# A change to a kernel

A Trainium2 kernel in Tile. Each change is traced through the code before it is run; then its result is given, and at the end why.

## The inputs

From the reference program:

~~~python
D_MODEL = 1024
BATCH = 1
SEQ = 512
DEPTH = 1
HEAD_DIM = 64
MEM_LEN = 256
GRID_W = 64
NA_HEADS = D_MODEL // (2 * HEAD_DIM)
NA_WIN_ROWS = 8
NA_WIN_COLS = 16
DIL_PAIRS = ((128, 1), (512, 4), (2048, 16))
DIL_GROUPS = len(DIL_PAIRS)
DIL_HEADS_PER_GROUP = D_MODEL // (4 * HEAD_DIM)
DIL_HEADS = DIL_GROUPS * DIL_HEADS_PER_GROUP
DIL_BLOCK = 128
MEM_HEADS = 4
T5_BUCKETS = 32
T5_MAX_DIST = 1024
N_GROUPS = 4
EXPERTS_PER_GROUP = 8
N_EXPERTS = N_GROUPS * EXPERTS_PER_GROUP
TOP_K = 2
D_EXPERT = D_MODEL // 2
MOE_BLOCK = 256
EPS = 1e-6
NEG_INF = -1e30
NA_W = NA_HEADS * HEAD_DIM
DIL_W = DIL_HEADS * HEAD_DIM
DIL_OUT_W = DIL_HEADS_PER_GROUP * HEAD_DIM
MEM_W = MEM_HEADS * HEAD_DIM
IN_COLS = 3 * NA_W + 3 * DIL_W + MEM_W
MIX_W = NA_W + DIL_OUT_W + MEM_W
IN_SPLITS = (NA_W, 2 * NA_W, 3 * NA_W, 3 * NA_W + DIL_W, 3 * NA_W + 2 * DIL_W, 3 * NA_W + 3 * DIL_W)
kernel_name = 'hybrid_natten_dilated_memory_hmoe_encoder'
_drawn_inputs = setup_inputs
def setup_inputs(seed: int = 0) -> dict:
    key = jax.random.key(seed)
    ks = jax.random.split(key, 18)
    f32 = jnp.float32
    def nrm(k, shape, sc):
        return jax.random.normal(k, shape, f32) * sc
    L = DEPTH
    return {
        'x': nrm(ks[0], (BATCH, SEQ, D_MODEL), 1.0),
        'mem': nrm(ks[1], (BATCH, MEM_LEN, D_MODEL), 1.0),
        'g_mix': 1.0 + nrm(ks[2], (L, D_MODEL), 0.02),
        'w_in': nrm(ks[3], (L, D_MODEL, IN_COLS), D_MODEL ** -0.5),
        'qk_gain': 1.0 + nrm(ks[4], (L, 3, 2, HEAD_DIM), 0.02),
        'na_rpb': nrm(ks[5], (L, NA_HEADS, 2 * NA_WIN_ROWS - 1, 2 * NA_WIN_COLS - 1), 0.1),
        't5_table': nrm(ks[6], (T5_BUCKETS, DIL_HEADS), 0.1),
        'g_mem': 1.0 + nrm(ks[7], (L, D_MODEL), 0.02),
        'w_mem_kv': nrm(ks[8], (L, D_MODEL, 2 * MEM_W), D_MODEL ** -0.5),
        'w_out': nrm(ks[9], (L, MIX_W, D_MODEL), MIX_W ** -0.5),
        'g_ffn': 1.0 + nrm(ks[10], (L, D_MODEL), 0.02),
        'w_r1': nrm(ks[11], (L, D_MODEL, N_GROUPS), D_MODEL ** -0.5),
        'b_r1': nrm(ks[12], (L, N_GROUPS), 0.01),
        'w_r2': nrm(ks[13], (L, D_MODEL, N_EXPERTS), D_MODEL ** -0.5),
        'b_r2': nrm(ks[14], (L, N_EXPERTS), 0.01),
        'w1': nrm(ks[15], (L, N_EXPERTS, D_MODEL, D_EXPERT), D_MODEL ** -0.5),
        'w3': nrm(ks[16], (L, N_EXPERTS, D_MODEL, D_EXPERT), D_MODEL ** -0.5),
        'w2': nrm(ks[17], (L, N_EXPERTS, D_EXPERT, D_MODEL), D_EXPERT ** -0.5),
    }
def setup_inputs(seed=0):
    import zlib
    import numpy as np
    out = dict(_drawn_inputs(seed))
    spreads = {}
    factors = {'g_mix': 3.76,
     'qk_gain': 4.464,
     'na_rpb': 2.933,
     't5_table': 3.163,
     'g_mem': 8.0,
     'b_r1': 23.648,
     'b_r2': 31.448,
     'g_ffn': 8.0}
    for name, (base, spread) in spreads.items():
        noise = np.random.default_rng([zlib.crc32(name.encode()), seed]).standard_normal(out[name].shape)
        drawn = base * np.exp(spread * noise) if base else spread * noise
        out[name] = jnp.asarray(drawn.astype(out[name].dtype))
    for name, factor in factors.items():
        out[name] = (out[name] * factor).astype(out[name].dtype)
    return out
~~~

## The kernel

This version passes the check below. Parts that the changes do not touch are left out, as marked.

~~~python
import math
from contextlib import ExitStack
import numpy as np
import concourse.bass as bass
import concourse.tile as tile
from concourse import mybir
from concourse.act_sets import SETS
from concourse.masks import make_identity
from concourse._compat import with_exitstack
F32 = mybir.dt.float32
F32R = mybir.dt.float32r
BF16 = mybir.dt.bfloat16
# ... lines 13 to 19 left out
P = 128
S = 512
D = 1024
KT = D // P
# ... lines 24 to 37 left out
def tile_encoder(ctx: ExitStack, tc, x, mem, g_mix, g_mem, g_ffk, w_in, w_kv, w_out, gains,
                 na_tab, dil_tab, w_r, b_r, w1, w3, w2, out):
    nc = tc.nc
    V = nc.vector
# ... lines 42 to 52 left out
    gx = cst.tile([P, KT], F32, name="gx")
    gm = cst.tile([P, KT], F32, name="gm")
    gfk = cst.tile([P, 2, KT], F32, name="gfk")
# ... lines 56 to 72 left out
    r2 = att_stack.enter_context(tc.tile_pool(name="r2", bufs=1, side="right"))
    wr = r2.tile([P, KT, 36], F32, name="wr")
    br = r2.tile([P, 36], F32, name="br")
    ps_stack = ExitStack()
    ps = ps_stack.enter_context(tc.tile_pool(name="ps", bufs=1, space=PS))
    def bank(tag, bufs, name):
        return ps.tile([P, 512], F32, name=name, tag=tag, bufs=bufs)
# ... lines 80 to 106 left out
    def phase():
        for g in sorted(active, key=lambda g: urgency.get(g, 5)):
# ... lines 109 to 124 left out
    def rstd_ops(st):
        return [
            ("V", 0.07, lambda: V.tensor_scalar(st[:, 1], st[:, 0], 1.0 / D, EPS, op0=ALU.mult, op1=ALU.add)),
            ("A", 0.1, lambda: nc.scalar.activation(st[:, 2], st[:, 1], AF.Ln)),
            ("A", 0.1, lambda: nc.scalar.activation(st[:, 2], st[:, 2], AF.Exp, scale=-0.5)),
            ("V", 0.07, lambda: V.tensor_mul(st[:, 3], st[:, 2], st[:, 2])),
            ("V", 0.07, lambda: V.tensor_mul(st[:, 3], st[:, 3], st[:, 1])),
            ("V", 0.07, lambda: V.tensor_scalar(st[:, 3], st[:, 3], -0.5, 1.5, op0=ALU.mult, op1=ALU.add)),
            ("V", 0.07, lambda: V.tensor_mul(st[:, 3], st[:, 3], st[:, 2])),
# ... lines 134 to 142 left out
    slots = [2 * NW - (8 * NG + 16) % (2 * NW)]
# ... lines 144 to 150 left out
    def halves(src, dst, eng=None):
        nc.scalar.activation(dst[0], src, AF.Copy)
# ... lines 153 to 155 left out
    class Group:
# ... lines 157 to 163 left out
        def load(self, parts=1):
            self.raw = granule("g", "wc").rearrange("p a (b c) -> p (a b) c", c=2 * P)
            src = self.src[:, self.col:self.col + 2 * P].rearrange("(k p) c -> p k c", p=P)
            for i in range(0, KT, KT // parts):
                ks = slice(i, i + KT // parts)
# ... lines 169 to 179 left out
        def products(self, a):
            if not self.dims:
                p = bank("pj", 2, "pj")
                for n, tok in enumerate(self.tokens(a)):
                    for k in range(KT):
                        amid.pop((a, k), lambda: None)()
                        th, tl = self.rows["h"][k][:, tok], self.rows["l"][k][:, tok]
                        o = p[0:th.shape[1], n * 2 * P:(n + 1) * 2 * P]
                        nc.tensor.matmul(o, th, self.hi[k], start=(k == 0), stop=False)
                        nc.tensor.matmul(o, th, self.lo[k], start=False, stop=False)
                        nc.tensor.matmul(o, tl, self.hi[k], start=False, stop=(k == KT - 1))
# ... lines 191 to 194 left out
            for k in range(4 * half, 4 * half + 4):
                h, l = self.hi[k][:, b * P:(b + 1) * P], self.lo[k][:, b * P:(b + 1) * P]
                th, tl = self.rows["h"][k], self.rows["l"][k]
                nc.tensor.matmul(self.p, h, th, start=(k == 0), stop=False)
                nc.tensor.matmul(self.p, h, tl, start=False, stop=False)
                nc.tensor.matmul(self.p, l, th, start=False, stop=(k == KT - 1))
# ... lines 201 to 219 left out
    def qk_post(g, a, p, gi, order, rot, fac, dst):
# ... lines 221 to 223 left out
        sq = r2.tile([P, 2 * P], F32, name="sq", tag="sq", bufs=1)
        raw = r2.tile([P, 4, 64], F32, name="raw", tag="raw", bufs=4)
        w = r2.tile([P, 3, 4], F32, name="rw", tag="rw", bufs=5)
        nc.scalar.activation(sq, p[:, 0:2 * P], AF.Square)
        nc.scalar.activation(raw.rearrange("p h d -> p (h d)"), p[:, 0:2 * P], AF.Copy)
# ... lines 229 to 231 left out
        V.tensor_scalar(w[:, 0], w[:, 0], rr(a), EPS, op0=ALU.mult, op1=ALU.add)
# ... lines 233 to 235 left out
        nc.scalar.activation(w[:, 1], w[:, 1], AF.Exp, scale=-0.5)
# ... lines 237 to 240 left out
        V.tensor_scalar(w[:, 2], w[:, 2], -0.5, 1.5, op0=ALU.mult, op1=ALU.add)
        V.scalar_tensor_tensor(w[:, 2], w[:, 2], r(a), w[:, 1], op0=ALU.mult, op1=ALU.mult)
        V.tensor_tensor(raw, raw, w[:, 2].unsqueeze(2).to_broadcast([P, 4, 64]), op=ALU.mult)
# ... lines 244 to 249 left out
        for hp in range(2):
            for d, s in places(dst[:, hp], q[:, hp * P:(hp + 1) * P], a, order, rot):
                nc.scalar.activation(d, s, AF.Copy, scale=gn[:, gi:gi + 1])
        g.left -= 1
    def v_post(g, a, p, fac, dst):
        yield
        yield 1
        nc.scalar.activation(dst, p[:, 0:2 * P], AF.Copy, scale=fac(a))
        g.left -= 1
    def v_edge(g, p):
        yield
        yield 1
        nc.scalar.activation(box_v["d"][0:64, 0, 0:256], p[0:64, 0:256], AF.Copy, scale=fac[0:64, 0, 0, 0:1])
        nc.scalar.activation(box_v["e"][0:64], p[0:64, 256:512].rearrange("p (h d) -> p h d", h=2), AF.Copy,
                             scale=fac[0:64, 2, 0, 0:1])
        g.left -= 1
    def v_turn(g, b, p, order, fac, dst):
# ... lines 267 to 269 left out
        if order == "cls":
            nc.scalar.activation(vt.rearrange("p (j s) -> p s j", j=4), by_tok(p), AF.Copy)
        else:
            d, s = by_col(vt), by_row(p)
            nc.scalar.activation(d[:, :, 8:64], s[:, :, 0:56], AF.Copy)
            nc.scalar.activation(d[:, :, 0:8], s[:, :, 56:64], AF.Copy)
# ... lines 276 to 283 left out
        V.tensor_tensor(dst, q.rearrange("p (i c) -> p i c", c=P),
                        fac.unsqueeze(2).to_broadcast([P, 4, P]), op=ALU.mult)
# ... lines 286 to 293 left out
    def softmax(lg, bias, lo, hi, pr, st, fill=True):
# ... lines 295 to 315 left out
    def evict_p(q, cs):
        m = len(cs)
        sv = r2.tile([P, 4, P], F32, name="pTs", tag="pT", bufs=2)[:, 0:2 * m].rearrange("p (j c) q -> p j c q", c=m)
# ... lines 319 to 332 left out
    live = [0]
# ... lines 334 to 337 left out
    def ptile(name):
        live[0] += 1
        return r2.tile([P, 2, 256], F32, name=name, tag="pr", bufs=NPR)
    NPR = 4
# ... lines 342 to 347 left out
    def mix_store(k, src, a=None):
# ... lines 349 to 356 left out
        nc.scalar.activation(h, src, AF.Copy)
        V.tensor_sub(l, src, h)
    def unit(g, place, a, qT, kT, ks, bias, lo, hi, v, vready, after, last, then=None):
# ... lines 360 to 362 left out
        pr = ptile("pr")
        st = r2.tile([P, 2, 4], F32, name="st", tag="st", bufs=6)
# ... lines 365 to 428 left out
    def dil_merge(hp, box):
        stt = dil[hp, "st"]
        yield
        cl = r2.tile([P, 4, 2, 2, 2], F32, name="cl", tag="nat", bufs=2)
        nat = r2.tile([P, 4, 2, 2, 2], F32, name="nat", tag="nat", bufs=2)
# ... lines 434 to 452 left out
        w = r2.tile([P, 6, 4, 2], F32, name="mrg", tag="mrg", bufs=2)
# ... lines 454 to 467 left out
        al = r2.tile([P, 4, 4], F32, name="al", tag="al", bufs=1)
# ... lines 469 to 484 left out
        acl = r2.tile([P, 4, 2, 2], F32, name="acl", tag="acl", bufs=2)
        V.tensor_copy(acl.rearrange("p j g h -> p (j g h)"), q[:, 0:16])
        box.append((w, acl))
    def dil_pv(hp, g, i, box, turn_of, vready):
# ... lines 489 to 525 left out
        if i == 3 and g == 1:
            tmp = r3.tile([P, 512], F32, name="dtmp", tag="dtmp", bufs=1)
            nc.scalar.activation(by_tok(tmp).rearrange("p s j -> p j s"), acc.rearrange("p (j s) -> p j s", j=4), AF.Copy)
# ... lines 529 to 542 left out
    mT = {c: [mT2[c][k // 2][:, k % 2, :] for k in range(KT)] for c in "hl"}
# ... lines 544 to 595 left out
    def room():
        return live[0] < NPR
# ... lines 598 to 607 left out
    for hp in range(2):
        dil[hp, "st"] = r2.tile([P, 4, 3, 2, 4], F32, name="dst", tag="dst", bufs=2)
# ... lines 610 to 623 left out
    def na_prefetch(n):
        if n < len(na_order) and n not in nab:
            hp, a = na_order[n]
            lo, hi = NA_KEYS[a]
            if not nab:
                box_v["b"] = rk.tile([P, 2, 2, 256], F32, name="nab", tag="G")
# ... lines 630 to 645 left out
    st = r2.tile([P, 4, 4], F32, name="rst", tag="rst", bufs=2)
    def rows_turn(a):
        q = [bank(f"lg{j}", 1, "rT") if a % 2 else pt("rT") for j in range(2)]
        for k in range(KT):
            nc.tensor.transpose(q[k // 4][:, k % 4 * P:(k % 4 + 1) * P], x_sb[:, a, k * P:(k + 1) * P], ident)
        return q
    def rows_split(a, q, *others):
        others = list(others) + [lambda: None] * 4
        ts = []
        for j in range(2):
            t = r2.tile([P, 2, 256], F32, name="rt", tag="pr", bufs=NPR).rearrange("p a (b c) -> p (a b) c", c=P)
            V.tensor_tensor(t, q[j].rearrange("p (b c) -> p b c", c=P), gx[:, 4 * j:4 * j + 4].unsqueeze(2).to_broadcast([P, 4, P]),
                            op=ALU.mult)
            ts.append(t)
        hl = [[hTg[p][j][:, :, a * P:(a + 1) * P] for p in "hl"] for j in range(2)]
        for j in range(2):
            nc.scalar.activation(hl[j][0], ts[j], AF.Copy)
# ... lines 663 to 666 left out
    def rows_squares(a):
        junk = r2.tile([P, D], BF16, name="junk", tag="pT", bufs=2)
        if a >= 2:
            V.tensor_tensor_reduce(junk, x_sb[:, a], x_sb[:, a], 1.0, 0.0, ALU.mult, ALU.add, st[:, 0, a:a + 1])
# ... lines 671 to 701 left out
    def factor(n):
        V.scalar_tensor_tensor(fac[:, n, 1], fac[:, n, 0], 1.0 / 64, fac[:, n, 0], op0=ALU.mult, op1=ALU.mult)
    mem_sb = granule("m", "mem_sb")
    ms = [[mem_sb[:, 2 * a + f] for f in range(2)] for a in range(2)]
    def mem_rows():
# ... lines 707 to 710 left out
        sm = r2.tile([P, 4, 4], F32, name="rst", tag="rst", bufs=2)
        for a in range(2):
            for f in range(2):
                junk = r2.tile([P, 512], BF16, name="junk", tag="pT", bufs=2)
                nc.scalar.activation(junk, ms[a][f], AF.Square, accum_out=sm[:, 0, 2 * f + a:2 * f + a + 1])
        for k in range(0, KT, 2):
# ... lines 717 to 724 left out
            for j in range(2):
                s = q[:, j * M:(j + 1) * M]
                nc.scalar.activation(mT["h"][k + j], s, AF.Copy, scale=gm[:, k + j:k + j + 1])
                V.scalar_tensor_tensor(mT["l"][k + j], s, gm[:, k + j:k + j + 1], mT["h"][k + j], op0=ALU.mult, op1=ALU.subtract)
            if k == 2:
                V.tensor_add(sm[:, 0, 0:2], sm[:, 0, 0:2], sm[:, 0, 2:4])
                V.tensor_copy(fac[:, 4, 0, 0:2], rstd_end(sm[:, :, 0:2]))
                V.scalar_tensor_tensor(fac[:, 4, 1, 0:2], fac[:, 4, 0, 0:2], 1.0 / 64, fac[:, 4, 0, 0:2], op0=ALU.mult, op1=ALU.mult)
    def consts_late():
# ... lines 734 to 741 left out
        V.tensor_tensor(wr, wr, gfk[:, 1].unsqueeze(2).to_broadcast([P, KT, 36]), op=ALU.mult)
# ... lines 743 to 786 left out
    def load_w(count=1):
        for _ in range(count):
# ... lines 789 to 800 left out
            if w == 1 and pr == NPAIR - 1 and q == 1:
                for k in (0, 2) if h else ():
                    for i in range(2):
                        nc.sync.dma_start(wt[pr, w, q, i][:, k:k + 2], w3[pr + 16 * i].rearrange("(p k) c -> p k c", k=KT)[:, 4 + k:6 + k, :])
            elif w < 2:
                nc.sync.dma_start(t, (w1, w3)[w][e].rearrange("(p k) c -> p k c", k=KT)[:, 4 * q:4 * q + 4, :])
# ... lines 807 to 855 left out
    x1 = xtile("x1")
    for a in range(4):
        nc.scalar.dma_start(x1[:, a], x_rows(x, a))
# ... lines 859 to 868 left out
    lg = r2.tile([P, 4, 36], F32, name="lgt")
# ... lines 870 to 876 left out
    at = small("at", [P, 4, 16])
    nc.gpsimd.iota(iota, pattern=[[1, P]], base=1, channel_multiplier=0, allow_small_or_imprecise_dtypes=True)
    nc.gpsimd.iota(places_, pattern=[[FAR, 2], [1, CAP]], base=1, channel_multiplier=0, allow_small_or_imprecise_dtypes=True)
    nc.gpsimd.iota(eid, pattern=[[1, NE]], base=0, channel_multiplier=0, allow_small_or_imprecise_dtypes=True)
    nc.gpsimd.memset(half[:, 0:16], 0.0)
    nc.gpsimd.memset(half[:, 16:32], FAR / P)
    nc.gpsimd.iota(pos1, pattern=[[P, 4]], base=1, channel_multiplier=1, allow_small_or_imprecise_dtypes=True)
    nc.gpsimd.iota(down, pattern=[[-1, 4]], base=4, channel_multiplier=0, allow_small_or_imprecise_dtypes=True)
    nc.gpsimd.memset(ones, 1.0)
    nc.gpsimd.memset(onef, 1.0)
    V.tensor_scalar(upper, iota, pos1[:, 0:1], None, op0=ALU.is_ge)
    def G_tile():
        return rk.tile([P, 4, 2, P], F32R, name="G", tag="G")
    th, tl, Gs, first_x = [None] * 4, [None] * 4, [], []
    class Task:
        def __init__(self, eng, dur, fn, deps):
            self.block = block[0]
            self.eng, self.dur, self.fn, self.deps, self.users = eng, dur, fn, [d for d in deps if d], []
            for d in self.deps:
                d.users.append(self)
            self.start, self.way = None, None
    tasks, block = [], [0]
    def task(eng, dur, fn, *deps):
        tasks.append(Task(eng, dur, fn, deps))
        return tasks[-1]
    def run_tasks():
        LAT = {"P": 0.15, "V": 0.13, "A": 0.2, "G": 0.15}
        def way(t):
            if t.way is None:
                t.way = t.dur + max([way(u) + (LAT[t.eng] if u.eng == t.eng != "P" else 0.2 if u.eng != t.eng else 0) for u in t.users], default=0)
            return t.way
        free, end, order, left = dict.fromkeys(LAT, 0.0), {}, [], list(tasks)
        for t in tasks:
            way(t)
        while left:
            best = None
            for t in left:
                if all(d in end for d in t.deps):
                    at = max([free[t.eng]] + [end[d] + (0 if d.eng == t.eng == "P" else LAT[d.eng] if d.eng == t.eng else 0.2) for d in t.deps])
                    key = (at, -t.way - LEAD * (3 - t.block))
                    if best is None or key < best[0]:
                        best = (key, t, at)
            _, t, at = best
            t.start, end[t] = at, at + t.dur
            free[t.eng] = at + t.dur
            left.remove(t)
            order.append(t)
        for t in order:
            t.fn()
    wop_order = ((0, 1), (0, 0), (1, 1), (2, 1), (3, 1), (1, 0), (2, 0), (3, 0))
    NF = 3
    FIRST, LISTED = wop_order[:NF], wop_order[NF:]
    LEAD = 1.0
    def route():
        x_done, sq_done, lgt_done, free_lg, tb_done, pt_free, rl_done, mb_done, wop_prev, f_done = {}, {}, {}, {}, {}, [], {}, {}, [], {}
        parts, last_p, x_got = {}, [], {}
        def add_x(a, n, p):
            sl = x1[:, a, n * 512:(n + 1) * 512]
            V.tensor_add(sl, sl, p)
        def square(a, n):
            junk = r3.tile([P, 512], BF16, name="junk", tag="dtmp", bufs=1)
            nc.scalar.activation(junk, x1[:, a, n * 512:(n + 1) * 512], AF.Square, accum_out=sqs[:, a, n:n + 1])
        def rows(a):
            st = {}
            def turn_x(n):
                st["q", n] = bank("pt", NPT, "tTp")
                for k in range(4):
                    c = n * 512 + k * P
                    nc.tensor.transpose(st["q", n][:, k * P:(k + 1) * P], x1[:, a, c:c + P], ident)
            def copy(n):
                if "tT" not in st:
                    st["tT"] = r3.tile([P, 2, 512], F32, name="tT", tag=("qTm", "kvm")[a % 2])
                nc.scalar.activation(st["tT"][:, n], st["q", n], AF.Copy)
            def logits_x(n):
                if n == 1:
                    st["l"] = bank(f"lg{a % 2}", 1, "rl")
                for k in range(4):
                    nc.tensor.matmul(st["l"][:, 0:36], st["tT"][:, n, k * P:(k + 1) * P], wr[:, 4 * n + k, :],
                                     start=(n == 1 and k == 0), stop=(n == 0 and k == 3))
            rl = None
            for n in (1, 0):
# ... lines 958 to 964 stand in the diff
            w = [task("V", 0.07, lambda: V.tensor_add(s[:, 0], sqs[:, a, 0:1], sqs[:, a, 1:2]), sq_done.get((a, 0)), sq_done.get((a, 1)))]
            for eng, dur, f in rstd_ops(s):
                w.append(task(eng, dur, f, w[-1]))
            r_done = w[-1]
            lgt = task("V", 0.17, lambda: V.scalar_tensor_tensor(lg[:, a], st["l"][:, 0:36], r, br, op0=ALU.mult, op1=ALU.add), rl, r_done)
            def high():
                if a < 3:
                    th[a], tl[a] = [qk_tile("th", F32R).rearrange("p a b -> p (a b)") for _ in range(2)]
                else:
                    t = big.tile([P, 4, 512], F32R, name="th3", tag="va")
# ... lines 975 to 991 stand in the diff
            def temp(*shape):
                n = used[0]
                used[0] += math.prod(shape)
                s = slice(n, used[0])
                return lambda: st["scr"][:, s].rearrange("p (k e) -> p k e", k=shape[0]) if len(shape) == 2 else st["scr"][:, s]
            d4, bias, ge, mm, d, fm, ps_, ix = temp(4), temp(4), temp(4), temp(16), temp(NE), temp(NE), temp(2), temp(2)
            C, Cg, best, where = temp(2, 16), temp(2, 16), temp(8), temp(8)
            G4, FL, o, g = lg[:, a, 0:4], lg[:, a, 4:36], O[:, :, a], gt[:, :, a]
            def m(i):
                return mm()[:, i:i + 1]
            def v(dur, fn, *deps):
                return task("V", dur, fn, *deps)
            def first():
                st["scr"] = r2.tile([P, 4, 64], F32, name="scr", tag="raw", bufs=4).rearrange("p h d -> p (h d)")
                V.tensor_reduce(m(0), G4, axis=AX.X, op=ALU.max)
            t0 = v(0.07, first, lgt)
            t = v(0.15, lambda: V.scalar_tensor_tensor(d4(), G4, m(0), down, op0=ALU.is_equal, op1=ALU.mult), t0)
            t = v(0.1, lambda: V.tensor_reduce(m(1), d4(), axis=AX.X, op=ALU.max), t)
            t = v(0.07, lambda: V.tensor_scalar(bias(), d4(), m(1), NEG, op0=ALU.not_equal, op1=ALU.mult), t)
            t = v(0.11, lambda: V.tensor_tensor(fm().rearrange("p (g e) -> p g e", g=4), FL.rearrange("p (g e) -> p g e", g=4),
                                                bias().unsqueeze(2).to_broadcast([P, 4, 8]), op=ALU.add), t)
            best_ = v(0.1, lambda: V.max(best(), fm()), t)
            t = v(0.15, lambda: V.max_index(where().bitcast(U32), best(), fm()), best_)
            t = v(0.07, lambda: V.tensor_copy(ix(), where()[:, 0:2].bitcast(U32)), t)
            o0, o1 = [v(0.14, lambda k=k: V.tensor_scalar(o[:, k], eid, ix()[:, k:k + 1], None, op0=ALU.is_equal), t) for k in range(2)]
            def rank_mm():
                st["q"] = bank(f"lg{a % 2}", 1, "rk")[:, 0:NE]
                nc.tensor.matmul(st["q"], ones, half, start=True, stop=False)
                for b in range(a):
                    nc.tensor.matmul(st["q"], ones, mb[:, b], start=False, stop=False)
                for k in range(2):
                    nc.tensor.matmul(st["q"], upper, o[:, k], start=False, stop=(k == 1))
            rk_ = task("P", 0.15, rank_mm, lgt, o0, o1, *[mb_done[b] for b in range(a)])
            mb_done[a] = v(0.1, lambda: V.tensor_add(mb[:, a], o[:, 0], o[:, 1]), o0, o1)
            t = v(0.14, lambda: V.tensor_mul(d(), mb[:, a], st["q"]), mb_done[a], rk_)
            t = v(0.1, lambda: V.tensor_add(at[:, a], d()[:, 0:16], d()[:, 16:32]), t)
            for j in range(2):
                def slots(j=j):
                    if not Gs:
                        Gs.append(G_tile())
                    V.tensor_scalar(Gs[0][:, a, j], places_, at[:, a, j:j + 1], None, op0=ALU.is_equal)
                G_last.append(v(0.2, slots, t))
            ge_ = v(0.07, lambda: V.tensor_scalar(ge(), G4, m(0), None, op0=ALU.subtract), t0)
            ge_ = task("A", 0.2, lambda: nc.scalar.activation(ge(), ge(), AF.Exp, accum_out=m(8)), ge_)
            e_ = v(0.07, lambda: V.tensor_sub(m(6), best()[:, 1:2], best()[:, 0:1]), best_)
            e_ = task("A", 0.1, lambda: nc.scalar.activation(m(6), m(6), AF.Exp), e_)
            g0 = v(0.1, lambda: V.tensor_scalar(g[:, 0:1], m(6), 1.0, m(8), op0=ALU.add, op1=ALU.mult), e_, ge_)
            g0 = v(0.07, lambda: V.reciprocal(g[:, 0:1], g[:, 0:1]), g0)
            g1 = v(0.07, lambda: V.tensor_mul(g[:, 1:2], g[:, 0:1], m(6)), g0)
            E, eng, slow = (V, "V", 1) if a in ON_DVE else (nc.gpsimd, "G", 2)
            def e(dur, fn, *deps):
                return task(eng, dur * slow, fn, *deps)
            c_ = e(0.1, lambda: E.tensor_add(C(), o[:, :, 0:16], o[:, :, 16:32]), o0, o1)
            def v0():
                t = (r3, r2)[a // 2].tile([P, S], F32R, name="val", tag=("vt", "pT")[a // 2], bufs=2)
                st["A"], st["v"] = t[:, 0:256].rearrange("p (k s) -> p k s", k=2), t[:, 256:352].rearrange("p (k v e) -> p k v e", k=2, v=3)
                E.tensor_scalar(st["v"][:, :, 0], C(), pos1[:, a:a + 1], None, op0=ALU.mult)
            v_ = e(0.17, v0, c_)
            vg = e(0.1, lambda: E.tensor_mul(Cg(), C(), g.unsqueeze(2).to_broadcast([P, 2, 16])), c_, g1)
            v1 = e(0.08, lambda: E.tensor_copy(st["v"][:, :, 1], Cg()), vg, v_)
            v2 = e(0.1, lambda: E.tensor_sub(st["v"][:, :, 2], Cg(), st["v"][:, :, 1]), v1)
# ... lines 1053 to 1059 stand in the diff
                    first_x.append(bank("pj", 2, "xq"))
                for k in (2 * i, 2 * i + 1):
                    for n, t in enumerate((th[a], tl[a])):
                        nc.tensor.matmul(first_x[i][:, (k % 2) * 256:(k % 2) * 256 + 256], t[:, k * P:(k + 1) * P], Gs[0][:, a],
# ... lines 1064 to 1070 stand in the diff
                    tb[0] = bank("pv", 1, "tb")
                for k in range(2):
                    nc.tensor.matmul(tb[0][:, 0:48], st["A"][:, k], st["v"][:, k].rearrange("p v e -> p (v e)"),
                                     start=(a == 0 and k == 0), stop=(a == 3 and k == 1))
            tb_done[a] = task("P", 0.1, table, A_[1], A_[0], v2, tb_done.get(a - 1))
        for a, n in LISTED:
            block[0] = a
            def mm(a=a, n=n):
                wo_products(a, n, (0, 1, 2, 3))
                parts[a, n] = pos[n]
            p = task("P", 2.57, mm, *wop_prev[-2:-1], *last_p)
            last_p[:] = [p]
            x_done[a, n] = task("V", 0.6, lambda a=a, n=n: add_x(a, n, parts[a, n]), p)
            wop_prev.append(x_done[a, n])
            sq_done[a, n] = task("A", 0.62, lambda a=a, n=n: square(a, n), x_done[a, n])
        G_last = []
        for a in range(4):
            block[0] = a
            rows(a)
        task("P", 3.0, lambda: None, x_got[3, 1])
        run_tasks()
    ON_DVE = (3,)
    tab = small("tab", [P, 32])
    slot = small("slot", [P, 4, 16])
    gate = small("gate", [P, 16])
    tb = [None]
    def wo_post(a, n, p, last):
        yield 6
        sl = x1[:, a, n * 512:(n + 1) * 512]
        V.tensor_add(sl, sl, p)
        if last:
            junk = r3.tile([P, 512], BF16, name="junk", tag="dtmp", bufs=1)
            nc.scalar.activation(junk, sl, AF.Square, accum_out=sqs[:, a, n:n + 1])
    pos = {}
    def wo_products(a, n, ks):
        p = pos[n] = bank("pj", 2, "wop")
        for k in ks:
            h, l = wo_parts[n, k]
            mh, ml = [t[:, k] for t in mixb[a]] if k < 4 else (mixh[k][:, a * P:(a + 1) * P], mixl[k][:, a * P:(a + 1) * P])
            nc.tensor.matmul(p, mh, h, start=(k == ks[0]), stop=False)
            nc.tensor.matmul(p, mh, l, start=False, stop=False)
            nc.tensor.matmul(p, ml, h, start=False, stop=(k == ks[-1]))
    def ready(ks):
        return lambda: all(mixh[k] for k in ks)
    for n in range(2):
        for a in range(4):
            def products():
                wo_products(a, n, (4, 5, 6, 7))
                join(wo_post(a, n, pos[n], False))
            def before():
                for w, k in (((1, 4 + a),), ((0, a), (1, a)))[n]:
                    wo_split(w, k)
                if a == 3 and n == 0:
                    load_wo(1, 0)
                if a == 0 and n == 1:
                    load_w()
                if a == 3 and n == 1:
                    load_w(4)
            until(ready((4, 5, 6, 7)))
            step(products, before)
    for a, n in FIRST:
        def products():
            wo_products(a, n, (0, 1, 2, 3))
            join(wo_post(a, n, pos[n], True))
        until(lambda: a in done_last)
        step(products)
    until(lambda: not active)
    assert not soft_q and not out_q
    route()
    load_w(2)
    keep.close()
    moe = ExitStack()
    ring_ = moe.enter_context(tc.tile_pool(name="ringd", bufs=1, reuse_waits="tile"))
    for kind in "dejk":
        rings[kind] = ring_
        ring_.tile([P, 4, 512], F32, name="place", tag="ring" + kind)
    load_w(4)
    att_stack.close()
    wk_ = moe.enter_context(tc.tile_pool(name="wk", bufs=1, side="right", reuse_waits="tile"))
    rings["v"] = rings["w"] = wk_
    for tag, n, bufs in (("xT", 2, 6), ("u", 2, 1), ("uT", 2, 1), ("ringw", 8, 1), ("ringv", 8, 1)):
        for _ in range(bufs):
            wk_.tile([P, n * 256], F32, name="place", tag=tag, bufs=bufs)
    def scale_x(q, k0):
        xT = wk_.tile([P, 2, 2 * P], F32, name="xT", tag="xT", bufs=6)
        V.tensor_tensor(xT, q, gfk[:, 0, k0:k0 + 2].unsqueeze(2).to_broadcast([P, 2, 2 * P]), op=ALU.mult)
        return xT
    xT = [scale_x(q.rearrange("p (k s) -> p k s", k=2), 2 * i) for i, q in enumerate(first_x)]
    for a in range(4):
        V.tensor_scalar(slot[:, a], tb[0][:, 0:16], float(a * P), None, op0=ALU.subtract)
# ... lines 1161 to 1170 left out
    def spread(pr):
        G = G_tile()
        V.tensor_tensor(G, places_.unsqueeze(1).unsqueeze(1).to_broadcast([P, 4, 2, P]),
                        at[:, :, pr:pr + 2].unsqueeze(3).to_broadcast([P, 4, 2, P]), op=ALU.is_equal)
        return G
    def gather(G, k0):
        q = trp("xTp")
        for k in (k0, k0 + 1):
            for n, (t, a) in enumerate((t, a) for a in range(4) for t in (th, tl)):
                nc.tensor.matmul(q[:, 2 * (k - k0):2 * (k - k0) + 2, :], t[a][:, k * P:(k + 1) * P], G[:, a],
# ... lines 1181 to 1184 left out
    def up_half(pr, w, q, p, between=()):
        for k in range(4 * q, 4 * q + 4):
            for h in range(2):
                o = pr % 2 * P + h * 64
                nc.tensor.matmul(p[h * 64:(h + 1) * 64, :], xT[k // 2][:, k % 2, o:o + 64], wt[pr, w, q, h][:, k % 4, :],
                                 start=(k == 0), stop=(k == KT - 1), skip_group_check=True)
# ... lines 1191 to 1194 left out
    def up(pr, w, between=()):
# ... lines 1196 to 1199 left out
    def combine(pr, c0, n, ot, yh, yl):
        def chunks():
            for a in range(4):
# ... lines 1203 to 1205 left out
                sl = x1[:, a, c0:c0 + n]
# ... lines 1207 to 1224 left out
    G = Gs[0]
# ... lines 1226 to 1228 left out
    def gate_half(pr):
        nonlocal G, between
        if pr:
            p1 = up(pr, 0, between)
        else:
# ... lines 1234 to 1237 left out
            xT.extend([gather(G, k0) for k0 in (4, 6)])
# ... lines 1239 to 1242 left out
        if pr % 2 == 0 and pr + 2 < NPAIR:
            G = spread(pr + 2)
        return u
    def hidden(pr, u):
# ... lines 1247 to 1255 left out
        if rest:
            nxt.append(gather(G, pr % 2 * 4))
# ... lines 1258 to 1261 left out
        nc.scalar.activation(uT, t, AF.Copy)
        if rest:
            nxt.append(gather(G, pr % 2 * 4 + 2))
# ... lines 1265 to 1267 left out
    def expert_out(pr, uT):
        ot = one_hot(pr)
        ys = [ps2.tile([P, 512], F32, name="y", tag="hy", bufs=2) for _ in range(2)]
        for q in range(2):
            for n, y in enumerate(ys):
# ... lines 1273 to 1277 left out
                if q:
                    yh, yl = [wk_.tile([P, 512], F32R, name="y" + c, tag="y" + c, bufs=2) for c in "hl"]
                    nc.scalar.activation(yh, y, AF.Copy, scale=gate[:, pr:pr + 1])
                    V.scalar_tensor_tensor(yl, y, gate[:, pr:pr + 1], yh, op0=ALU.mult, op1=ALU.subtract)
                    between.append(combine(pr, n * 512, 512, ot, yh, yl))
            load_w(2)
    def last_out(pr, uT):
# ... lines 1285 to 1294 left out
        def gated(c0, n):
            yh, yl = [wk_.tile([P, 512], F32R, name="y" + c, tag="xT", bufs=6)[:, 0:n] for c in "hl"]
            nc.scalar.activation(yh, yt[c0], AF.Copy, scale=gate[:, pr:pr + 1])
            V.scalar_tensor_tensor(yl, yt[c0], gate[:, pr:pr + 1], yh, op0=ALU.mult, op1=ALU.subtract)
# ... lines 1299 to 1302 left out
        def store(c, c0, a):
            sl = x1[:, a, c0:c0 + 512]
# ... lines 1305 to 1328 left out
    for pr in range(NPAIR - 1):
# ... lines 1330 to 1341 left out
    with tc.If(flag > 0):
        with tc.tile_pool(name="ov", bufs=1) as ov, tc.tile_pool(name="ovps", bufs=1, space=PS) as ovs:
            with tc.For_i(0, NE) as e:
                ws = []
                for w, (src, kk) in enumerate(((w1, KT), (w3, KT), (w2, 4))):
                    t = ov.tile([P, kk, KT * 512 // kk], F32, name=f"ow{w}")
# ... lines 1348 to 1350 left out
                for a in range(4):
# ... lines 1352 to 1354 left out
                    V.tensor_add(t, th[a], tl[a])
                    o = ov.tile([P, D], F32, name="ovo")
                    nc.sync.dma_start(o, x_rows(out, a))
                    tT = ov.tile([P, KT, P], F32, name="ovtT")
                    for k in range(KT):
# ... lines 1360 to 1363 left out
                    for w in range(2):
                        p = ovs.tile([P, F], F32, name=f"ovh{w}")
                        for k in range(KT):
                            nc.tensor.matmul(p, tT[:, k], ws[w][:, k], start=(k == 0), stop=(k == KT - 1))
# ... lines 1368 to 1376 left out
                    for n in range(2):
# ... lines 1378 to 1380 left out
                        V.scalar_tensor_tensor(o[:, n * 512:(n + 1) * 512], y, gv, o[:, n * 512:(n + 1) * 512],
                                               op0=ALU.mult, op1=ALU.add)
                    nc.sync.dma_start(x_rows(out, a), o)
def _tables(na_rpb, t5_table):
# ... lines 1385 to 1387 left out
    rp = np.concatenate([na_rpb.reshape(8, 15 * 31), np.full((8, 1), neg, np.float32)], axis=1)
# ... lines 1389 to 1403 left out
    tp = np.concatenate([t5_table, np.full((1, 12), neg, np.float32)], axis=0)
# ... lines 1405 to 1412 left out
def _layout(inp):
# ... lines 1414 to 1416 left out
    d = {
        "x": a["x"][0], "mem": a["mem"][0],
        "g_mix": a["g_mix"][0].reshape(KT, P).T, "g_mem": a["g_mem"][0].reshape(KT, P).T, "g_ffk": np.stack([a["g_ffn"][0].reshape(P, KT), a["g_ffn"][0].reshape(KT, P).T], axis=1),
# ... lines 1420 to 1441 left out
~~~

## The check

Each version is built for the chip and then run in the instruction-level simulator with its race detector on. The run must end, and the outputs must be finite and agree with the reference within bounds. A version can fail by a data race, a semaphore race, a deadlock, NaN or inf, wrong values, a read of memory that it has not written, or a refusal by the build. The simulator fills memory that was never written with NaN and refuses most reads of bytes that still belong to an earlier tile. Tile gives a tile its slot at its first write; tiles of one tag take their slots in the order in which the code first writes them, while other ready work may be reordered; a deadlock over slots is found when the kernel is built.

## Change 1, to the kernel above

~~~diff
--- before.py
+++ after.py
@@ -958,7 +958,7 @@
                 t = task("P", 0.44, lambda n=n: turn_x(n), x_done.get((a, n)), *pt_free[-NPT:][:1] if len(pt_free) >= NPT else ())
                 c = task("A", 0.48, lambda n=n: copy(n), t, rl_done.get(a - 2))
                 pt_free.append(c)
-                rl = task("P", 0.8, lambda n=n: logits_x(n), c, rl, free_lg.get(a - 2))
+                rl = task("P", 0.8, lambda n=n: logits_x(n), c, rl, *free_lg.get(a - 2, ()))
             rl_done[a] = rl
             s = rst[:, :, a:a + 1]
             r = s[:, 3]
@@ -975,17 +975,14 @@
                     th[a], tl[a] = t[:, 0:2].rearrange("p a b -> p (a b)"), t[:, 2:4].rearrange("p a b -> p (a b)")
                 nc.scalar.activation(th[a].rearrange("p (k q) -> p q k", k=KT), x1[:, a].rearrange("p (q k) -> p q k", k=KT),
                                      AF.Copy, scale=r)
-            def full(n):
-                st["f", n] = r2.tile([P, 2, 256], F32, name="xr", tag="pr", bufs=NPR).rearrange("p a b -> p (a b)")
-                nc.scalar.activation(st["f", n].rearrange("p (k q) -> p q k", k=4),
-                                     x1[:, a].rearrange("p (q k) -> p q k", k=KT)[:, :, 4 * n:4 * n + 4], AF.Copy, scale=r)
             def low(n):
                 c = slice(n * 512, (n + 1) * 512)
-                nc.gpsimd.tensor_sub(tl[a][:, c], st["f", n], th[a][:, c])
-            hi_done = task("A", 1.05, high, r_done)
+                V.scalar_tensor_tensor(tl[a][:, c].rearrange("p (k q) -> p k q", k=4),
+                                       x1[:, a].rearrange("p (q k) -> p k q", k=KT)[:, 4 * n:4 * n + 4], r,
+                                       th[a][:, c].rearrange("p (k q) -> p k q", k=4), op0=ALU.mult, op1=ALU.subtract)
+            hi_done = task("A", 2.05, high, r_done)
             for n in range(2):
-                f_done[a, n] = task("A", 0.62, lambda n=n: full(n), r_done, f_done.get((a - 2, n)))
-                f_done[a, n] = task("G", 1.23, lambda n=n: low(n), hi_done, f_done[a, n])
+                f_done[a, n] = task("V", 0.72, lambda n=n: low(n), hi_done)
             choose(a, lgt)
         def choose(a, lgt):
             st, used = {}, [0]
@@ -1053,7 +1050,7 @@
             rc = task("A", 0.2, lambda: nc.scalar.activation(rank[:, a], st["q"], AF.Copy), rk_)
             t = [v(0.11, lambda k=k: V.tensor_tensor_reduce((d, fm)[k](), o[:, k], st["q"], 1.0, 0.0, ALU.mult, ALU.add, ps_()[:, k:k + 1]), rk_, t)
                  for k in range(2)]
-            free_lg[a] = t[1]
+            free_lg[a] = (*t, rc)
             A_ = [e(0.24, lambda k=k: E.tensor_scalar(st["A"][:, k], places_, ps_()[:, k:k + 1], None, op0=ALU.is_equal), t[k], v_) for k in range(2)]
             def first_gather(i):
                 if a == 0:
@@ -1064,7 +1061,7 @@
                                          start=(a == 0 and k % 2 == 0 and n == 0), stop=(a == 3 and n == 1), skip_group_check=True)
             gt_ = None
             for i in range(2):
-                gt_ = task("P", 0.43, lambda i=i: first_gather(i), *G_last[-2:], f_done[a, 0], x_got.get((a - 1, i)), last_p[0], gt_)
+                gt_ = task("P", 0.43, lambda i=i: first_gather(i), *G_last[-2:], f_done[a, 0], x_got.get((a - 1, i)), last_p[0], gt_, x_done[LISTED[i - 2]])
                 x_got[a, i] = gt_
             def table():
                 if a == 0:
~~~

### Trace

1. The hunks, in order.
 - Hunk 1: the `logits_x` task takes `*free_lg.get(a - 2, ())`. It touches the PSUM tags `lg0` and `lg1`, one slot each.
 - Hunk 2a: `full` goes, and with it the two `xr` tiles per `a` of tag "pr" in `r2`.
 - Hunk 2b: `low` moves from GpSimd to Vector as one `scalar_tensor_tensor`. It writes `tl[a][:, c]` and reads `x1[:, a]`, `r` and `th[a][:, c]`.
 - Hunk 2c: the duration of `high` becomes 2.05, and `f_done` is one Vector task behind `hi_done`.
 - Hunk 3: `free_lg[a]` becomes the tuple `(*t, rc)`.
 - Hunk 4: `first_gather` also depends on `x_done[LISTED[i - 2]]`, which concerns the two slots of `pj`.

2. Hunks 1 and 3: does the tuple reach every user correctly? The printed uses of `free_lg` are its creation as a dict, the `.get(a - 2, ())` and the assignment. For a = 0 and 1 the default is an empty tuple, so the star adds nothing. For a = 2 three Tasks are added: the two `tensor_tensor_reduce` tasks and `rc`. `Task` iterates `deps` and appends itself to each one's `users`, which needs Task objects, and these are Task objects.

3. Who reads bank `lg0` before a = 2 takes it? The tile "rl" of a = 0 is read by `lgt`. The tile "rk" is read by the `tensor_mul` into `d()`, by the two reduces and by `rc`. The reduces depend on the older `t`, the `at` add, which follows the `tensor_mul`. The tuple therefore places all readers ahead of `logits_x(1)` of a = 2 in emission order. With one slot, `rk` of a = 0 is also written after `lgt` of a = 0, because `rk_` lists `lgt`. The order of first writes is rl0, rk0, rl2, rk2, each behind its predecessor's readers. No cycle follows from this: `rc` and the reduces of a = 0 depend only on tasks of a = 0 and on `mb_done` of lower rows, which is an empty list for a = 0. For a = 3 the order is the same with `lg1` and row 1; there `turn_x(0)` of row 1 also waits for a copy of row 0 and for `x_done[(1, 0)]`, which is behind `wop` tasks alone, so no cycle follows there either. This place closes.

4. Hunk 2a: what leaves with `full`? It wrote `st["f", n]`, whose only printed reader was the old `low`; the new one does not name it. `choose` makes its own `st`, `{}`, so it does not share the key. The "pr" slots gain room. The old chain through `f_done.get((a - 2, n))` existed to pace the `xr` slots; no printed reader of it remains. A removed allocation can leave no reader without a writer here.

5. Hunk 2c and the order of `low`. `hi_done` depends on `r_done`, and `f_done[a, n]` depends on `hi_done`. So `th[a]`, `tl[a]` and `r` are set before `low` is emitted: `high` assigns the Python entries `th[a], tl[a]` and writes `th[a]`. `r` is `s[:, 3]`, a [P, 1] slice of `rst`, last written by the end of `rstd_ops`. The data orders are Tile's semaphores. `tl[a]` is first written by `low(0)`, and the gather for i = 0, 1 reads columns k*128 for k = 0 to 3, that is 0 to 511, which is exactly `low(0)`'s half; it lists `f_done[a, 0]`. The later `gather` for k0 = 4 and 6 runs after `route()`. The order is sound.

6. Hunk 4: indices. `LISTED` is `wop_order[3:]`, that is (2, 1), (3, 1), (1, 0), (2, 0), (3, 0). For i = 0 the index is -2, giving (2, 0); for i = 1 it is -1, giving (3, 0). Both keys of `x_done` are set in the `LISTED` loop, which runs before `rows`. The two `xq` tiles take `pj` after the last two `wop` tiles have been added to `x1`. Since `last_p` chains the P tasks of `wop`, and those depend only on earlier `x_done` entries, no cycle arises.

7. Hunk 2b: engine and memory. Vector may read and write SBUF for all of these operands; `x1` is taken as F32 from its adds, while `th` and `tl` are F32R. The file does the like in `V.scalar_tensor_tensor(yl, y, ..., yh, ...)`, with an F32R output. In formula, x * r - th is the low part of the scaled row. What remains is the layout, so the three access patterns are counted.

8. Operand shapes of `low`, n = 0.
 - `tl[a]` is [128, 1024] and `c` is 0:512. `.rearrange("p (k q) -> p k q", k=4)` gives [128, 4, 128].
 - `th[a][:, c]` with the same rearrange gives [128, 4, 128].
 - `x1[:, a]` is [128, 1024]. `.rearrange("p (q k) -> p q k", k=KT)` with KT = 8 gives [128, 128, 8], with axis 1 being q and axis 2 being k. `[:, 4 * n:4 * n + 4]` cuts axis 1, so the result is [128, 4, 8].
 
 Is axis 1 perhaps k? The pattern's right-hand side is `p q k`, so it is not. The removed `full` used the same pattern with `[:, :, 4 * n:4 * n + 4]`, cutting axis 2 and leaving [128, 128, 4], matched by an output viewed as `p q k`. The new output is viewed as `p k q`, which would need an input in `p k q` order.

9. Element counts: in0 names 32 elements per partition, while in1 and the output name 512. For n = 1 the cut is q = 4 to 7, again [128, 4, 8]. The same holds for every a from 0 to 3, for a = 3 with `tl[3]` from the tile `th3`. Last axes 8 and 128 differ, and no broadcast joins them. The operands of an elementwise instruction cannot be paired: 32 values cannot feed 512 results. The Trainium skill says that Vector writes are counted exactly against the destination pattern, but about the builder's shape test it does not say.

10. When is it met? `low` is called by `run_tasks()` while the kernel is traced, before anything is simulated. An elementwise builder given [128, 4, 8], [128, 4, 128] and an output [128, 4, 128] has a mismatch in plain sight. Should it be let through, wrong values or a hang would be the next possibilities, since columns of the wrong q would be used.

11. Weighing. The `lg` banks, the `pj` order, the removed "pr" tiles and the task dependencies close. The one certain fault is the slice on the q axis in `low`, present on every schedule and reached during building. The forecast is that the build refuses the operands of the new `scalar_tensor_tensor`; finite wrong values come a distant second.

Verdict before the run: the build refuses it (chance of passing: 3 in 100).

### Result

The version passed the check.

## Why change 1 passed

A near version deadlocked:

~~~text
DeadlockException: Deadlock detected!
Tile rl_4887 (needed by I-4888, InstMatmult from kernel.py::954) is waiting for a slot of tag 'lg1' of pool 'ps' (bufs=1); all of that tag's slots are held by rk_4856.
If the tiles on a line above must be live at the same time, raise bufs= for their tag or give some of them another tag.
  line 1435, in kernel: with _tile.TileContext(nc) as tc:
~~~

From that version to this one:

~~~diff
--- before.py
+++ after.py
@@ -1051,5 +1051,5 @@
             t = [v(0.11, lambda k=k: V.tensor_tensor_reduce((d, fm)[k](), o[:, k], st["q"], 1.0, 0.0, ALU.mult, ALU.add, ps_()[:, k:k + 1]), rk_, t)
                  for k in range(2)]
-            free_lg[a] = (t[1], rc)
+            free_lg[a] = (*t, rc)
             A_ = [e(0.24, lambda k=k: E.tensor_scalar(st["A"][:, k], places_, ps_()[:, k:k + 1], None, op0=ALU.is_equal), t[k], v_) for k in range(2)]
             def first_gather(i):
~~~

The weakest place is the single-slot PSUM tag of `bank(f"lg{a % 2}", 1, ...)`. Rows 1 and 3 share `lg1`, which takes "rl" and "rk" of row 1, then "rl" and "rk" of row 3. The "rk" bank has four readers: the multiply into `d()`, two `tensor_tensor_reduce` and `rc`. The multiply precedes both reduces through `t`, but the comprehension gives both reduces the same earlier `t`, so neither waits for the other. A dependency on `t[1]` therefore says nothing about `t[0]`.

`run_tasks` orders the emission by `deps`, and Tile gives slots in the order of first writes. `free_lg[a] = (*t, rc)` with `*free_lg.get(a - 2, ())` puts all the readers before the next "rl" matmul.

The near version lists `(t[1], rc)`. Its message has `rl_4887` waiting for `lg1` while `rk_4856` holds it. The missing task is `t[0]`, the only reader of that bank that no dependency puts before the matmul; the message does not name it, nor the rest of the cycle. The kernel before the change listed only `t[1]` and passed; no printed dependency protected it, so likely its emission order did, which no printed run shows. The rule on slots comes from the check's text and the message. A simulator pass settles nothing about the chip.

The trace in hindsight. Step 8 went wrong, and steps 9 to 11 rest on it. It read the input of `low` as if axis 1 were q. The operand is `x1[:, a].rearrange("p (q k) -> p k q", k=KT)[:, 4 * n:4 * n + 4]`: k stands first, so the view is [128, 8, 128] and the cut is [128, 4, 128], 512 elements, equal to `th[a][:, c]` and `tl[a][:, c]` as `p k q`. The pattern `p q k` is that of `high`, which has no cut, and of the removed `full`, where it goes with a cut on the last axis. That the new cut has no second colon, and that the other two operands are `p k q`, would have shown it. The 32 elements of step 9 are thus false, and no refusal follows.

Step 3 gave the right closing for the `lg` banks, but did not say that the two reduces are unordered between themselves, which is why the whole list is needed.

To carry over. When a single-slot tile's next user waits on chosen readers, check that every reader is listed or precedes a listed one; tasks made in one comprehension with the same dependency do not order each other. Recopy a new access pattern's right-hand side before counting its axes.
